# A change to a kernel

A Trainium2 kernel in raw Bass. Each change is traced through the code before it is run; then its result is given, and at the end why.

## The inputs

From the reference program:

~~~python
D_MODEL = 1024
BATCH = 1
SEQ = 512
DEPTH = 1
CHUNK = 64
Q_BLOCK = 128
EPS = 1e-6
DN_HEADS = 8
DN_DK = 128
DN_DV = 128
DN_CONV = 4
MLA_HEADS = 8
MLA_NOPE = 128
MLA_ROPE = 64
MLA_DV = 128
MLA_KV_RANK = 256
ROPE_THETA = 10000.0
D_FF = 2816
FFN_CONV = 3
DN_QK = DN_HEADS * DN_DK
DN_V = DN_HEADS * DN_DV
MLA_QD = MLA_HEADS * (MLA_NOPE + MLA_ROPE)
MLA_VD = MLA_HEADS * MLA_DV
IN_SPLITS = (DN_QK, DN_QK, DN_V, DN_V, DN_HEADS, DN_HEADS, MLA_QD, MLA_KV_RANK, MLA_ROPE, D_MODEL, D_MODEL)
D_IN = DN_QK * 2 + DN_V * 2 + DN_HEADS * 2 + MLA_QD + MLA_KV_RANK + MLA_ROPE + 2 * D_MODEL
HEAD_DIM = 64
RWKV_HEADS = 8
RWKV_WIDTH = RWKV_HEADS * HEAD_DIM
ATT_HEADS = 8
ATT_WIDTH = ATT_HEADS * HEAD_DIM
IDX_HEADS = 8
IDX_DIM = 64
DECAY_RANK = 64
AAA_RANK = 64
GATE_RANK = 128
MAX_TOPK = 256
D_FF_2 = ((8 * D_MODEL // 3 + 255) // 256) * 256
NORM_EPS = 1e-6
LNX_EPS = 64e-5
RWKV_COLS = 3 * RWKV_WIDTH + DECAY_RANK + AAA_RANK + GATE_RANK
ATT_COLS = 3 * ATT_WIDTH
def setup_inputs(seed=0):
    out = dict(first_inputs(seed))
    for name, value in second_inputs(seed + 1).items():
        if name != "x":
            out[name + "_2"] = value
    return out
def setup_inputs(seed=0):
    import zlib
    import numpy as np
    out = dict(_drawn_inputs(seed))
    spreads = {}
    factors = {'norm1_w': 7.674,
     'dn_norm_w': 8.0,
     'mla_kv_norm_w': 8.0,
     'mla_w_uk': 2.77,
     'mla_q_norm_w': 8.0,
     'mla_k_norm_w': 8.0,
     'norm2_w': 18.355,
     'ffn_conv_b': 25.565,
     'w_decay_up_2': 70.848,
     'k_k_2': 200.0,
     'k_a_2': 12.707,
     'lnx_g_2': 200.0,
     'lnx_b_2': 200.0,
     'norm1_g_2': 5.786,
     'w0_2': 26.568,
     'r_k_2': 6.86,
     'w_o_att_2': 23.841,
     'norm2_g_2': 64.0}
    for name, (base, spread) in spreads.items():
        noise = np.random.default_rng([zlib.crc32(name.encode()), seed]).standard_normal(out[name].shape)
        drawn = base * np.exp(spread * noise) if base else spread * noise
        out[name] = __import__('jax').numpy.asarray(drawn.astype(out[name].dtype))
    for name, factor in factors.items():
        out[name] = (out[name] * factor).astype(out[name].dtype)
    return out
~~~

## The kernel

This version passes the check below. Parts that the changes do not touch are left out, as marked.

~~~python
from contextlib import ExitStack
import numpy as np
import concourse.bass as bass
from concourse import mybir
F32 = mybir.dt.float32
F32R = mybir.dt.float32r
I32 = mybir.dt.int32
ALU = mybir.AluOpType
ACT = mybir.ActivationFunctionType
AX_X = mybir.AxisListType.X
P = 128
S = 512
D = 1024
KD = D // P
NT = S // P
H = 8
FF = 2816
NF = FF // P
HALF = H // 2
RANK = 256
ROPE = 64
N64 = 64
TOPK = 128
EPS = 1e-6
LNX_EPS = 64e-5
NEG = -1e30
LOW = -3e38
PANEL = 2048
RAW = 2
SPLIT = 2
ADA_BASE = (8, 16, 34, 42)
ADA_AFTER = (0, 1, 3, 4, 6, 7, 9, 10)
L2_AFTER = {4: 0, 6: 1, 8: 2, 10: 3}
class Jobs:
    def __init__(self):
        self.bank_of, self.use_of, self.last = {}, {}, {}
        self.banks, self.turns, self.uses = tuple(range(8)), {}, [0] * 8
        self.steps, self.open = 0, []
        self.panels, self.release = {}, []
    def begin(self, key):
        n = self.turns.get(self.banks, 0)
        self.turns[self.banks] = n + 1
        b = self.banks[n % len(self.banks)]
        self.bank_of[key], self.use_of[key] = b, self.uses[b]
        self.uses[b] += 1
        self.open.append(key)
    def end(self, key, part):
        if key is None:
            key = self.open.pop()
        elif key in self.open:
            self.open.remove(key)
        self.steps += 1
        self.last[key] = self.steps
        if part is not None:
            self.last[key + (part,)] = self.steps
    def panel(self, stage, i):
        if (stage, i) not in self.panels:
            self.panels[stage, i] = len(self.panels)
            self.release.append(0)
        return self.panels[stage, i]
class Counting:
    def wait_ge(self, *wanted):
        pass
    def then_inc(self, *told):
        pass
    def matmul(self, *operands, **marks):
        return self
# ... lines 68 to 88 left out
    wide = np.zeros((6, P, S), np.float32)
# ... lines 90 to 96 left out
    wide[3] = np.cos(ang)
    wide[4] = np.sin(ang)
    wide[5] = (np.arange(S) % 64 != 0)[None, :]
# ... lines 100 to 102 left out
COLS = [("one", 1), ("eps", 1), ("qscale", 1), ("lnx", 1), ("ln1024", 1), ("b_ada", 48), ("norm1", 8), ("conv", 96), ("dn_norm", 1),
# ... lines 104 to 107 left out
COL_AT, NCOLS = {}, 0
# ... lines 109 to 111 left out
GDN_BETWEEN = {1: [("kq", 0)], 2: [("kq", 1)], 3: [("kt", 0)], 4: [("kt", 1)], 5: [("vt", 0)], 6: [("vt", 1)]}
RW_BETWEEN = {1: [("vrow", 0), ("rn", 0)], 2: [("rn", 1)], 3: [("rb", 0), ("brow", 0)], 4: [("nv", 0), ("rb", 1)],
              5: [("rk", 0), ("rk", 1), ("krow", 0)]}
UNITS = [(h, qt) for h in range(H) for qt in range(NT)]
PANELS = [("qkv", 12), ("z", 4), ("mkv", 2), ("mq", 6), ("ukv", 2)]
PANELS += [(f"{what}{fb}", 2) for fb in range(2) for what in ("gate_dn", "y_dn", "gate_mla", "y_mla")]
PANELS += [("wo", 4), ("up", 22), ("down", 12), ("rkv", 6), ("wag", 1), ("ai", 3), ("aq", 4), ("av", 2), ("gate_a", 4), ("yr", 2),
# ... lines 119 to 123 left out
def build(nc, a):
    jobs = Jobs()
    last, panels, panel_release = jobs.last, jobs.panels, jobs.release
    def bank(name, i=0):
        return jobs.bank_of[name, i]
    def use(name, i=0):
        return jobs.use_of[name, i]
    with ExitStack() as ctx:
        def sb(name, shape, dt=F32):
            return ctx.enter_context(nc.sbuf_tensor(name, shape, dt))
        sems = {}
        def sem(name):
            if name not in sems:
                sems[name] = ctx.enter_context(nc.semaphore(name))
            return sems[name]
        with nc.sbuf_tensor("xT", [P, KD, S], F32) as xT:
# ... lines 140 to 143 left out
        W = sb("W", [P, SPLIT, 2, PANEL], F32R)
        with nc.sbuf_tensor("ar", [P, 50, S], F32) as ar:
# ... lines 146 to 148 left out
        wide = sb("wide", [P, 4, S])
# ... lines 150 to 160 left out
        ps = ctx.enter_context(nc.psum_tensor("ps", [P, 8, S], F32))
        def col(name, i=0, n=1):
            return cols[:, COL_AT[name] + i:COL_AT[name] + i + n]
        def const(name):
            return cm[:, CONST_128.index(name), :]
# ... lines 166 to 172 left out
        def pst(name, i=0):
            return ps[:, bank(name, i), :]
        split_before = {}
        def ahead(eng, name, i=0):
            if eng in split_before:
                split_before[eng](last[name, i])
        def filled(eng, name, i=0):
            ahead(eng, name, i)
            eng.wait_ge(pe_done, last[name, i])
        def read(name, i=0):
            return bank_read[bank(name, i)], use(name, i) + 1
        def emptied(eng, name, i=0):
            ahead(eng, name, i)
            eng.wait_ge(*read(name, i))
        def linker(eng, chain):
            n = [0]
            def link(ins, s=None, value=None):
                if s is None:
                    n[0] += 1
                    s, value = chain, n[0]
                ins.then_inc(s, 1)
                eng.wait_ge(s, value)
            return link
        def tile(i):
            return ar[:, i, :]
        def tileR(i):
            return arR[:, i, :]
        def parts_in(high, low):
            return lambda k: (tileR(high[k]), tileR(low[k]))
        def h_mix(k):
            return hH[:, k, :], xL[:, k, :]
        def h_ff(k):
            return hH[:, k, :], tileR(H_LOW + k)
        def pair(i, hf):
            return ar[:, i + hf, :].rearrange("p (h c) -> p h c", c=P)
        def heads(i, h):
            return ar[:, i + h // HALF, (h % HALF) * P:(h % HALF + 1) * P]
        Q0, K0, V0 = 0, 8, 16
        BASES = {"gdn": (26, 36, 38, 40, 42), "rw": (36, 38, 40, 42, 44)}
        DT, AM, ATT, KD_ROW, VB, QE, XTR, XX, MK, P1, EGB, VN, ST = 24, 26, 28, 30, 32, 34, 36, 38, 40, 42, 44, 48, 46
        RHS = DT
        LORA = 46
# ... lines 215 to 217 left out
        AQ, AK, QI, KI, AV, SEL, SCO, WORK, REL, OA, MERGE = 4, 8, 12, 16, 18, 22, 25, 28, (29, 17), 35, 42
        OM_MU, OM_KA, EC, WI, TOP8 = 0, 14, 24, 56, 88
        QN, QR, KN, KR, MV, CKV, KROPE, KRW = 24, 32, 36, 44, 0, 8, 10, 11
        MIX = 0
        H_LOW, G_HIGH, G_LOW, NG, G_REST = 42, 4, 20, 16, 36
        O_DN_HIGH, O_MLA_HIGH, MIX_HIGH = list(range(36, 44)), [32, 33, 34, 35, 44, 45, 46, 47], list(range(16, 24))
        CKV_HIGH, Y_HIGH, MERGE_HIGH = [12, 13], list(range(30, 34)), list(range(12, 20))
        def bh(x, n=P):
            return x.unsqueeze(2).to_broadcast([x.shape[0], x.shape[1], n])
        def bm(x, n=HALF):
            return x.unsqueeze(1).to_broadcast([x.shape[0], n, x.shape[1]])
        def heads4(name, i=0):
            return pst(name, i).rearrange("p (h c) -> p h c", c=P)
        AB_X, AB_A, AB_E, AB_B, G, GC, EGC, KDEC, BE, BETA, AB_R = range(11)
        def tok(which, t, lo=0, n=8):
            return sm4[:, which, t, lo:lo + n]
        RS_Q, RS_K = (15, 48, 44, 45), (15, 48, 12, 13)
        SPLIT_AT = {"ckv": 0, "o_dn": 2, "o_mla": 10, "mix": 18, "y_rw": 26, "o_dsa": 30, "merged": 34}
        def part_ready(which, name, k):
            return sem(f"operand_{which}"), SPLIT_AT[name] + k + 1
        def norm_step(what, name, i=0):
            n = int(name[3:]) - 1
            return sem(f"norm_{what}"), n + 1 if what in ("rstd", "added") else KD * n + i + 1
        T_OF = {"rms1": 25, "rms2": 10, "rms3": 34, "rms4": 10}
        def tensor_program(pe, te, counting):
            mm, turn = te.matmul, te.transpose
            def begin(name, i=0):
                if counting:
                    jobs.begin((name, i))
                if use(name, i):
                    pe.wait_ge(bank_read[bank(name, i)], use(name, i))
            def end(ins, job=None, part=None):
                if counting:
                    jobs.end(job, part)
                ins.then_inc(pe_done, 1)
            def done_with(stage, i):
                if counting:
                    panel_release[panels[stage, i]] = jobs.steps
            def panel(stage, i=0, width=256):
                n = jobs.panel(stage, i)
                pe.wait_ge(panel_low, n + 1)
                return [W[:, n % SPLIT, j, :].rearrange("p (k c) -> p k c", c=width) for j in range(2)]
            def product(out, lhs, rhs, first, final):
                mm(out, lhs[0], rhs[0], start=first, stop=False)
                mm(out, lhs[0], rhs[1], start=False, stop=False)
                return mm(out, lhs[1], rhs[0], start=False, stop=final)
            def project(stage, src, jobs, ready=None, kt=KD, per=2, i0=0):
                for i in range(i0, i0 + jobs):
                    w = panel(stage, i // per, PANEL // kt)
                    begin(stage, i)
                    for k in range(kt):
                        if ready and i == 0:
                            pe.wait_ge(*ready(k))
                        ins = product(pst(stage, i), [x[:, k, (i % per) * P:(i % per + 1) * P] for x in w], src(k), k == 0, k == kt - 1)
                    end(ins)
                    done_with(stage, i // per)
            def narrow_product(name, n, count):
                pe.wait_ge(sem("narrow"), count)
                begin(name)
                for k in range(KD):
                    ins = product(pst(name)[0:n, :], [narrow[:, j, k * n:(k + 1) * n] for j in range(2)], h_mix(k), k == 0, k == KD - 1)
                end(ins)
            def narrow_turn(name, src, n):
                emptied(pe, name)
                begin(f"{name}_turn")
                for t in range(NT):
                    ins = turn(pst(f"{name}_turn")[:, t * n:(t + 1) * n], src[0:n, t * P:(t + 1) * P], const("ident")[0:n, 0:n])
                end(ins)
            def tokens(x, t):
                return [part[:, t * P:(t + 1) * P] for part in x]
            def column_sums(name, i, squares, waits=(), sel="ones"):
                begin(name, i)
                for k, sq in enumerate(squares):
                    if k < len(waits):
                        pe.wait_ge(*waits[k])
                    ins = mm(pst(name, i), sel[k] if isinstance(sel, list) else const(sel), sq,
                             start=(k == 0), stop=(k == len(squares) - 1))
                end(ins)
            def inverse(name, t, levels, between, job):
                am, xtr, xx, mk, p1 = BASES[name]
                for hf in range(2):
# ... lines 299 to 329 left out
                                ins = mm(heads4((name, "x", t, lv, hf))[:, h, :], pair(xtr, hf)[:, h, :], pair(p1, hf)[:, h, :],
                                         start=True, stop=True)
                            end(ins)
            def attention(name, units, score, value, smt, ptt):
                n = len(units)
                for u in range(n + 3):
                    if u < n:
                        h, qt = units[u]
                        begin((name, "scores", u))
                        end(score(pst((name, "scores", u))[:, 0:(qt + 1) * P], h, qt))
                    if 2 <= u < n + 2:
                        h, qt = units[u - 2]
                        pe.wait_ge(sem(f"{name}_probs"), u - 1)
                        begin((name, "turn", u - 2))
                        for kt in range(qt + 1):
                            ins = turn(pst((name, "turn", u - 2))[:, kt * P:(kt + 1) * P],
                                                      tile(smt[(u - 2) % 4])[:, kt * P:(kt + 1) * P], const("ident"))
                        end(ins)
                    if u >= 3:
                        h, qt = units[u - 3]
                        emptied(pe, (name, "turn", u - 3))
                        begin((name, "values", u - 3))
                        for kt in range(qt + 1):
                            out, lhs = value(pst((name, "values", u - 3)), h, kt)
                            ins = mm(out, lhs, tile(ptt[(u - 3) % 2])[:, kt * P:(kt + 1) * P], start=(kt == 0), stop=(kt == qt))
                        end(ins)
            def feed_forward(sfx, norm):
                project("up" + sfx, h_ff, 44, lambda k: norm_step("low", norm, k))
                for p in range(4):
                    jobs = (2 * p, 2 * p + 1)
                    for s in range(3):
                        w = panel("down" + sfx, 3 * p + s)
                        nk = min(8, NF - 8 * s)
                        if p == 0:
                            pe.wait_ge(sem("gated_low" + sfx), min(8 * s + 8, NF))
                        for m, i in enumerate(jobs):
                            if s == 0:
                                begin("down" + sfx, i)
                            for k in range(nk):
                                kk = 8 * s + k
                                g = (tileR(G_HIGH + kk), tileR(G_LOW + kk)) if kk < NG else (hH[:, kk - NG, :], tileR(G_REST + kk - NG))
                                ins = product(pst("down" + sfx, i), [x[:, k, m * P:(m + 1) * P] for x in w], g, kk == 0, kk == NF - 1)
                            end(ins, ("down" + sfx, i), s)
                        done_with("down" + sfx, 3 * p + s)
            def block_1():
# ... lines 375 to 413 left out
                def gdn_job(what, t, hf):
                    c = slice(t * P, (t + 1) * P)
                    begin((what, t, hf))
                    for h in range(hf * HALF, (hf + 1) * HALF):
                        out = heads4((what, t, hf))[:, h % HALF, :]
                        if what in ("kk", "kq"):
                            ins = mm(out, tile(K0 + h)[:, c], tile((K0 if what == "kk" else Q0) + h)[:, c], start=True, stop=True)
                        else:
                            ins = turn(out, tile((K0 if what == "kt" else V0) + h)[:, c], const("ident"))
                    end(ins)
# ... lines 424 to 487 left out
                latent = parts_in(CKV_HIGH, [CKV, CKV + 1])
                pe.wait_ge(*part_ready("low", "ckv", 1))
                for h in range(H):
                    begin("uk", h)
# ... lines 492 to 514 left out
                emptied(pe, "mv", 7)
                def score(out, h, qt):
                    if qt == 0:
                        pe.wait_ge(sem("k_scaled"), h + 1)
                    b = slice(64 * (h % 2), 64 * (h % 2) + 64)
                    mm(out, tile(QN + h)[:, qt * P:(qt + 1) * P], tile(KN + h)[:, 0:(qt + 1) * P], start=True, stop=False)
                    return mm(out, tile(QR + h // 2)[b, qt * P:(qt + 1) * P], tile(KR + h // 2)[b, 0:(qt + 1) * P],
                              start=False, stop=True)
                def value(out, h, kt):
                    return out[:, 0:P], ar[:, MV + 2 * kt + h // 4, (h % 4) * P:(h % 4 + 1) * P]
                project("gate_dn0", h_mix, 2)
# ... lines 526 to 537 left out
            def head64(x, h):
                return x[64 * (h % 2):64 * (h % 2) + 64]
            def block_2():
# ... lines 541 to 667 left out
                emptied(pe, "av", 3)
                def score(out, h, qt):
                    return mm(out, head64(tile(AQ + h // 2), h)[:, qt * P:(qt + 1) * P], head64(tile(AK + h // 2), h)[:, 0:(qt + 1) * P],
                              start=True, stop=True)
                def value(out, h, kt):
                    return head64(out, h)[:, 0:P], tile(AV + kt)[:, h * 64:(h + 1) * 64]
                attention("dsa", UNITS, score, value, (30, 31, 32, 29), (33, 34))
                project("gate_b", h_mix, 8)
                project("ya", parts_in(Y_HIGH, range(OA, OA + 4)), 8, lambda k: part_ready("low", "o_dsa", k), kt=4, per=4)
                project("wout", parts_in(MERGE_HIGH, range(MERGE, MERGE + 8)), 8, lambda k: part_ready("low", "merged", k))
                column_sums("rms4", 0, [tile(i) for i in (0, 6, 7)],
                            [norm_step("added", "rms4"), norm_step("squares", "rms4", 6), norm_step("squares", "rms4", 7)])
# ... lines 680 to 688 left out
        def _(sp):
            sp.dma_start(cols[:], a["cols"]).then_inc(cols_in, 16)
            sp.dma_start(cT[:], a["cT"]).then_inc(cols_in, 16)
            def load_ada(i):
                if i >= 4:
                    sp.wait_ge(sem("ada_used"), i - 2)
                b = i if i < 4 else 2 + i % 2
                sp.dma_start(ar[:, ADA_BASE[b]:ADA_BASE[b] + 8, :], a["ada"][i]).then_inc(ada_in[b], 16)
# ... lines 697 to 703 left out
            for (stage, i), n in panels.items():
                if n >= RAW:
                    sp.wait_ge(panel_low, n - RAW + 1)
                sp.dma_start(raw[:, n % RAW, :], a["panels"][PANEL_AT[stage] + i]).then_inc(panel_in[n % RAW], 16)
                if n == 1:
                    sp.dma_start(wab[:], a["wab"]).then_inc(ab_in, 16)
                    sp.dma_start(wide[:], a["wide"]).then_inc(sem("wide_in"), 16)
                    sp.dma_start(trig[:, 0, :].bitcast(I32), a["posb"]).then_inc(pos_in, 16)
                if n in ada_loads:
# ... lines 713 to 724 left out
                if (stage, i) == ("wout", 0):
                    sp.wait_ge(sem("x_kept"), 16)
                    sp.wait_ge(pe_done, last["gate_b", 7])
                    sp.dma_start(xT[:], a["out"]).then_inc(sem("x3_in"), 16)
            for i in range(0, KD, 2):
# ... lines 730 to 733 left out
        def _(pe):
            tensor_program(pe, nc.tensor, False)
        @block.scalar
        def _(act):
            link = linker(act, sem("act_chain"))
            af = nc.scalar.activation
            highs = [0]
            def split(value):
                while highs[0] < len(panel_release):
                    n = highs[0]
                    if n >= SPLIT:
                        if panel_release[n - SPLIT] > value:
                            break
                        act.wait_ge(pe_done, panel_release[n - SPLIT])
                    highs[0] += 1
                    act.wait_ge(panel_in[n % RAW], 16 * (n // RAW + 1))
                    link(nc.scalar.copy(W[:, n % SPLIT, 0, :], raw[:, n % RAW, :]), panel_high, n + 1)
            def high(dst, src, done, value):
                link(nc.scalar.copy(dst, src), done, value)
            def high_input(name, shift=None):
                for i in range(KD):
                    act.wait_ge(*norm_step("scaled", name, i))
                    if shift is None:
                        high(hH[:, i, :], tile(T_OF[name] + i % 4), *norm_step("high", name, i))
                    else:
                        link(af(hH[:, i, :], tile(T_OF[name] + i % 4), ACT.Identity, bias=shift(i)), *norm_step("high", name, i))
            def high_gated(sfx, i):
                if i < NG:
                    emptied(act, "up" + sfx, 4 * (i // 2) + 2 + i % 2)
                    high(tileR(G_HIGH + i), tile(i % 4), sem("gated_high" + sfx), i + 1)
            def high_rest(sfx):
                for i in range(NG, NF):
                    if i == NG:
                        filled(act, "up" + sfx, 43)
                    emptied(act, "up" + sfx, 4 * (i // 2) + 2 + i % 2)
                    high(hH[:, i - NG, :], tile(G_REST + i - NG), sem("gated_high" + sfx), i + 1)
            def squares(name, base, k=KD):
                for i in range(k):
                    link(af(tile(base + i), xT[:, i, :], ACT.Square), *norm_step("squares", name, i))
            def rstd(job, i, tmp, out, scale, done, value, bias="eps", power_bias=0.0):
                filled(act, job, i)
                link(af(tmp, pst(job, i), ACT.Ln, bias=col(bias), scale=scale), *read(job, i))
                link(af(out, tmp, ACT.Exp, bias=power_bias, scale=-0.5), done, value)
            def logarithm_next():
                link(af(st[:, 60:61], col("one"), ACT.Ln))
            def rstds(job, jobs, tiles, scale, done, used=None, bias="eps", power_bias=0.0):
                for i in jobs:
                    filled(act, job, i)
                    if used and i >= len(tiles):
                        act.wait_ge(used, i - len(tiles) + 1)
                    out = tile(tiles[i % len(tiles)])
                    link(af(out, pst(job, i), ACT.Ln, bias=col(bias), scale=scale), *read(job, i))
                for i in jobs:
                    out = tile(tiles[i % len(tiles)])
                    link(af(out, out, ACT.Exp, bias=power_bias, scale=-0.5), done, i + 1)
            def inverse(name, t, levels):
# ... lines 790 to 793 left out
                for lv in range(1, levels):
# ... lines 795 to 797 left out
                    if name == "rw":
                        for what, dst in (("vrow", VROW), ("brow", BROW), ("krow", KROW), ("nv", NVT)):
                            if (what, 0) in RW_BETWEEN[lv]:
                                filled(act, (what, t, 0))
                                link(nc.scalar.copy(tile(dst), pst((what, t, 0))), *read((what, t, 0)))
            def attention(name, units, scale, smt, ptt, out):
                n = len(units)
                for u in range(n + 3):
                    if u < n:
                        h, qt = units[u]
                        w = (qt + 1) * P
                        act.wait_ge(sem(f"{name}_peak"), u + 1)
                        link(af(tile(smt[u % 4])[:, 0:w], tile(smt[u % 4])[:, 0:w], ACT.Exp, bias=st[:, u % 4:u % 4 + 1],
                                scale=scale, accum_out=st[:, 4 + u % 4:5 + u % 4]), sem(f"{name}_exp"), u + 1)
                    if 2 <= u < n + 2:
                        h, qt = units[u - 2]
                        w = (qt + 1) * P
                        filled(act, (name, "turn", u - 2))
                        if u >= 4:
                            filled(act, (name, "values", u - 4))
                        link(nc.scalar.copy(tile(ptt[(u - 2) % 2])[:, 0:w], pst((name, "turn", u - 2))[:, 0:w]), *read((name, "turn", u - 2)))
                    if u >= 3:
                        h, qt = units[u - 3]
                        filled(act, (name, "values", u - 3))
                        dst, src = out(h, qt, pst((name, "values", u - 3)))
                        link(nc.scalar.copy(dst, src), *read((name, "values", u - 3)))
            def gelu(sfx):
                for p in range(11):
                    for i in (2 * p, 2 * p + 1):
                        emptied(act, "up" + sfx, 4 * p + i % 2)
                        link(af(tile(i % 4), tile(i % 4), ACT.Gelu), sem("gelu" + sfx), i + 1)
                    for i in (2 * p, 2 * p + 1):
                        high_gated(sfx, i)
                high_rest(sfx)
# ... lines 832 to 898 left out
                            high(tileR(CKV_HIGH[k]), tile(CKV + k), *part_ready("high", "ckv", k))
# ... lines 900 to 920 left out
                    high(tileR(O_DN_HIGH[h]), tile(V0 + h), *part_ready("high", "o_dn", h))
                for h in range(H):
                    high(tileR(O_MLA_HIGH[h]), tile(QN + h), *part_ready("high", "o_mla", h))
# ... lines 924 to 939 left out
                    high(tileR(MIX_HIGH[i]), tile(MIX + i), *part_ready("high", "mix", i))
# ... lines 941 to 947 left out
            def block_2():
# ... lines 949 to 1003 left out
                    high(tileR(Y_HIGH[p]), tile(RHO + p), *part_ready("high", "y_rw", p))
# ... lines 1005 to 1021 left out
                for m in range(8):
                    filled(act, "gate_a", m)
                    link(af(tile(MERGE + m), pst("gate_a", m), ACT.Sigmoid), *read("gate_a", m))
                attention("dsa", UNITS, 64 ** -0.5, (30, 31, 32, 29), (33, 34),
                          lambda h, qt, src: (tile(OA + h // 2)[64 * (h % 2):64 * (h % 2) + 64, qt * P:(qt + 1) * P],
                                              src[64 * (h % 2):64 * (h % 2) + 64, 0:P]))
                for p in range(4):
                    high(tileR(Y_HIGH[p]), tile(OA + p), *part_ready("high", "o_dsa", p))
                for m in range(8):
                    filled(act, "gate_b", m)
                    link(af(tile(AQ + m), pst("gate_b", m), ACT.Sigmoid), *read("gate_b", m))
                for m in range(8):
                    ahead(act, "ya", m)
                    act.wait_ge(sem("merged"), m + 1)
                    high(tileR(MERGE_HIGH[m]), tile(MERGE + m), *part_ready("high", "merged", m))
                for i in range(KD):
# ... lines 1038 to 1061 left out
        def _(dve):
            link = linker(dve, sem("dve_chain"))
            v = nc.vector
            tt, ts, stt = v.tensor_tensor, v.tensor_scalar, v.scalar_tensor_tensor
            def low(dst, src, high_part):
                return tt(dst, src, high_part.bitcast(F32), ALU.subtract)
            def lows(name, high_tiles, base):
                for k, t in enumerate(high_tiles):
                    dve.wait_ge(*part_ready("high", name, k))
                    link(low(tileR(base + k), tile(base + k), tileR(t)), *part_ready("low", name, k))
            def normed(name, rs, scale, shift, dst, kept=None):
                dve.wait_ge(*norm_step("rstd", name))
                for i in range(KD + 2):
                    if i < KD:
                        link(stt(tile(T_OF[name] + i % 4), xT[:, i, :], scale(i), rs, ALU.mult, ALU.mult), *norm_step("scaled", name, i))
                    if i >= 2:
                        j = i - 2
                        dve.wait_ge(*norm_step("high", name, j))
                        if kept and j == 0:
                            dve.wait_ge(*kept)
                        t, h = tile(T_OF[name] + j % 4), hH[:, j, :]
                        if shift is None:
                            link(low(dst(j), t, h), *norm_step("low", name, j))
                        else:
                            link(stt(dst(j), t, shift(j), h.bitcast(F32), ALU.add, ALU.subtract), *norm_step("low", name, j))
            def causal_conv(job, i, out, taps, done, value, bias=None):
                src = pst(job, i)
                n = len(taps)
                link(ts(out, src, taps[-1], bias, ALU.mult, ALU.add if bias is not None else ALU.bypass))
                for j in range(1, n):
                    ins = stt(out[:, j:S], src[:, 0:S - j], taps[n - 1 - j], out[:, j:S], ALU.mult, ALU.add)
                    if j < n - 1:
                        link(ins)
                    else:
                        link(ins, *read(job, i))
            def inverse(name, t, levels, between, job):
                am, xtr, xx, mk, p1 = BASES[name]
                for hf in range(2):
                    dve.wait_ge(sem(f"{name}_masked0"), 2 * t + hf + 1)
                    link(tt(pair(xtr, hf), bm(const("ident")), pair(mk, hf), ALU.subtract), sem(f"{name}_xt0"), 2 * t + hf + 1)
                for lv in range(1, levels):
                    for hf in range(2):
# ... lines 1104 to 1107 left out
                        if lv < levels - 1:
                            link(tt(pair(xx, hf), pair(xx, hf), heads4((name, "x", t, lv, hf)), ALU.subtract), *read((name, "x", t, lv, hf)))
                    for what, hf in between[lv]:
                        job(what, t, hf)
            def attention(name, units, scale, smt, bias, before=None):
                n = len(units)
                for u in range(n + 1):
                    if u < n:
                        h, qt = units[u]
                        w = (qt + 1) * P
                        if before:
                            before(u)
                        filled(dve, (name, "scores", u))
                        if u >= 4:
                            filled(dve, (name, "turn", u - 4))
                        link(v.tensor_tensor_reduce(out=tile(smt[u % 4])[:, 0:w], in0=pst((name, "scores", u))[:, 0:w], in1=bias(qt),
                                                    scale=1.0, scalar=LOW, op0=ALU.add, op1=ALU.max,
                                                    accum_out=st[:, 8 + u % 4:9 + u % 4]), *read((name, "scores", u)))
                        link(ts(st[:, u % 4:u % 4 + 1], st[:, 8 + u % 4:9 + u % 4], -scale, None, ALU.mult), sem(f"{name}_peak"), u + 1)
                    if u >= 1:
                        h, qt = units[u - 1]
                        w = (qt + 1) * P
                        dve.wait_ge(sem(f"{name}_exp"), u)
                        r = st[:, 12 + (u - 1) % 4:13 + (u - 1) % 4]
                        link(v.reciprocal(r, st[:, 4 + (u - 1) % 4:5 + (u - 1) % 4]))
                        link(ts(tile(smt[(u - 1) % 4])[:, 0:w], tile(smt[(u - 1) % 4])[:, 0:w], r, None, ALU.mult), sem(f"{name}_probs"), u)
            def gated_up(sfx, conv):
                for p in range(11):
                    for j in range(2):
                        i, job = 2 * p + j, 4 * p + j
                        filled(dve, "up" + sfx, job)
                        if i >= 4:
                            dve.wait_ge(sem("gated_low" + sfx), min(i - 3, NG))
                        conv(job, i, tile(i % 4))
                    for j in range(2):
                        i, job = 2 * p + j, 4 * p + 2 + j
                        filled(dve, "up" + sfx, job)
                        dve.wait_ge(sem("gelu" + sfx), i + 1)
                        link(tt(tile(i % 4) if i < NG else tile(G_REST + i - NG), tile(i % 4), pst("up" + sfx, job), ALU.mult), *read("up" + sfx, job))
            def tell(s, value):
                link(v.memset(st[:, 63:64], 0.0), s, value)
            def rope(dst, src, job, i, tmp):
                filled(dve, job, i)
                link(tt(tmp, pst(job, i), trig[:, 1, :], ALU.mult), *read(job, i))
                link(tt(dst, src, trig[:, 0, :], ALU.mult))
                link(tt(dst, dst, tmp, ALU.add))
# ... lines 1154 to 1156 left out
                def ada_products(i):
                    b = i if i < 4 else 2 + i % 2
                    dve.wait_ge(ada_in[b], 16 if i < 4 else 16 * (i // 2))
                    if i >= 3:
                        filled(dve, "ada", i - 2)
                    acc = tile(32 + i % 2)
                    link(ts(acc, tile(ADA_BASE[b]), st[:, 0:1], None, ALU.mult))
                    for k in range(1, KD):
                        ins = stt(acc, tile(ADA_BASE[b] + k), st[:, k:k + 1], acc, ALU.mult, ALU.add)
                        if k < KD - 1:
                            link(ins)
                    link(ins, sem("ada_used"), i)
                def ada_out(i):
                    filled(dve, "ada", i)
                    link(tt(modT[:, 4 * i:4 * i + 4], pst("ada", i)[:, 0:4], col("b_ada", 4 * i, 4), ALU.add), *read("ada", i))
# ... lines 1172 to 1179 left out
                def unit_heads(g):
                    for i in range(4 * g, 4 * g + 4):
                        dve.wait_ge(sem("l2_rstd"), i + 1)
                        link(tt(tile(Q0 + i), tile(Q0 + i), tile(28 + i % 4), ALU.mult), sem("qk_normed"), i + 1)
# ... lines 1184 to 1216 left out
                def gdn_job(what, t, hf):
                    h0 = hf * HALF
                    filled(dve, (what, t, hf))
                    dst, factor = {"kq": (ATT, pair(DT, hf)), "kt": (KD_ROW, bh(tok(KDEC, t, h0, 4))), "vt": (VB, bh(tok(BETA, t, h0, 4)))}[what]
                    link(tt(pair(dst, hf), heads4((what, t, hf)), factor, ALU.mult), *read((what, t, hf)))
# ... lines 1222 to 1310 left out
                def conv(job, i, dst):
                    causal_conv("up", job, dst, [col("fconv", 3 * i + j) for j in range(3)], None, None, bias=col("fbias", i))
# ... lines 1313 to 1317 left out
            def block_2():
# ... lines 1319 to 1352 left out
                def rw_job(what, t, par):
                    if what in ("rn", "rb", "rk"):
                        dst, mask = {"rn": (NTR, "strict64"), "rb": (BRT, "incl64"), "rk": (KRT, "incl64")}[what]
                        filled(dve, (what, t, par))
                        link(tt(pair(dst, par), heads4((what, t, par)), bm(const(mask)), ALU.mult), *read((what, t, par)))
# ... lines 1358 to 1420 left out
                for m in range(8):
                    filled(dve, "yr", m)
                    emptied(dve, "gate_a", m)
                    link(tt(tile(MERGE + m), tile(MERGE + m), pst("yr", m), ALU.mult), *read("yr", m))
                attention("dsa", UNITS, 64 ** -0.5, (30, 31, 32, 29),
                          lambda qt: tile(SEL + qt - 1)[:, 0:(qt + 1) * P] if qt else wide[:, 1, S - P:S])
                lows("o_dsa", Y_HIGH, OA)
                for m in range(8):
                    filled(dve, "ya", m)
                    emptied(dve, "gate_b", m)
                    link(tt(tile(AQ + m), tile(AQ + m), pst("ya", m), ALU.mult), *read("ya", m))
                    link(tt(tile(MERGE + m), tile(MERGE + m), tile(AQ + m), ALU.add), sem("merged"), m + 1)
                lows("merged", MERGE_HIGH, MERGE)
                dve.wait_ge(sem("x3_in"), 16)
                for i in range(KD):
# ... lines 1436 to 1453 left out
        def _(pool):
# ... lines 1455 to 1457 left out
            lows = [0]
            def split(value):
                while lows[0] < len(panel_release):
                    n = lows[0]
                    if n >= SPLIT and panel_release[n - SPLIT] > value:
                        break
                    lows[0] += 1
                    pool.wait_ge(panel_high, n + 1)
                    link(tt(W[:, n % SPLIT, 1, :], raw[:, n % RAW, :], W[:, n % SPLIT, 0, :].bitcast(F32), ALU.subtract), panel_low, n + 1)
            split_before[pool] = split
            def add_squares(name, base, stage=None):
                for i in range(1, KD - 2):
                    if stage:
                        ahead(pool, stage, i)
                    pool.wait_ge(*norm_step("squares", name, i))
                    ins = tt(tile(base), tile(base), tile(base + i), ALU.add)
                    if i < KD - 3:
                        link(ins)
                    else:
                        link(ins, *norm_step("added", name))
            def low_gated(sfx):
                for i in range(NF):
                    ahead(pool, "up" + sfx, 43 if i >= NG else 4 * (i // 2) + 2 + i % 2)
                    pool.wait_ge(sem("gated_high" + sfx), i + 1)
                    if i < NG:
                        link(tt(tileR(G_LOW + i), tile(i % 4), tileR(G_HIGH + i).bitcast(F32), ALU.subtract), sem("gated_low" + sfx), i + 1)
                    else:
                        rest = G_REST + i - NG
                        link(tt(tileR(rest), tile(rest), hH[:, i - NG, :].bitcast(F32), ALU.subtract), sem("gated_low" + sfx), i + 1)
# ... lines 1487 to 1556 left out
_T = 2 * np.pi
TURN = [201.0 / 32.0]
# ... lines 1559 to 1561 left out
PI_IN = float(np.nextafter(np.float32(np.pi), np.float32(0)))
def _panels(w, width=256, size=PANEL):
    out = []
    kt = w.shape[0] // P
    per = size // width
    for n in range(0, w.shape[1], width):
        for k in range(0, kt, per):
            part = w[k * P:min(kt, k + per) * P, n:n + width]
            x = np.zeros((P, per, width), w.dtype)
            x[:, :part.shape[0] // P, :part.shape[1]] = part.reshape(-1, P, part.shape[1]).transpose(1, 0, 2)
            out.append(x.reshape(P, size))
    return out
def _col(v):
    return np.asarray(v).reshape(-1, P).T
def _row(v):
    return np.broadcast_to(np.asarray(v).reshape(1, -1), (P, np.asarray(v).size))
def _pairs(w, n):
    k = w.shape[0]
    return w.reshape(k, 2, n // 256, 256).transpose(0, 2, 1, 3).reshape(k, 2 * n)
# ... lines 1581 to 1598 left out
    cm, wide, inv = constants()
# ... lines 1600 to 1634 left out
def kernel(**inputs):
    import concourse.bacc as bacc
    from concourse.bass_utils import run_bass_kernel_spmd
    arrays = lay_out(inputs)
    nc = bacc.Bacc("TRN2", target_bir_lowering=False, num_devices=1)
    aps = {n: nc.dram_tensor(n + "_dram", x.shape, mybir.dt.from_np(x.dtype), kind="ExternalInput").ap() for n, x in arrays.items()}
    aps["out"] = nc.dram_tensor("out_dram", (P, KD, S), F32, kind="ExternalOutput").ap()
    build(nc, aps)
    r = run_bass_kernel_spmd(nc, [{n + "_dram": x for n, x in arrays.items()}], core_ids=[0])
    y = r.results[0]["out_dram"]
    return np.ascontiguousarray(y.transpose(1, 0, 2).reshape(D, S).T).reshape(1, S, D)
~~~

## The check

Each version is built for the chip and then run in the instruction-level simulator with its race detector on. The run must end, and the outputs must be finite and agree with the reference within bounds. A version can fail by a data race, a semaphore race, a deadlock, NaN or inf, wrong values, a read of memory that it has not written, or a refusal by the build. The simulator fills memory that was never written with NaN and refuses most reads of bytes that still belong to an earlier tile.

## Change 1, to the kernel above

~~~diff
--- before.py
+++ after.py
@@ -34,13 +34,13 @@
 class Jobs:
     def __init__(self):
         self.bank_of, self.use_of, self.last = {}, {}, {}
-        self.banks, self.turns, self.uses = tuple(range(8)), {}, [0] * 8
+        self.turns, self.uses = {}, [0] * 8
         self.steps, self.open = 0, []
         self.panels, self.release = {}, []
-    def begin(self, key):
-        n = self.turns.get(self.banks, 0)
-        self.turns[self.banks] = n + 1
-        b = self.banks[n % len(self.banks)]
+    def begin(self, key, banks):
+        n = self.turns.get(banks, 0)
+        self.turns[banks] = n + 1
+        b = banks[n % len(banks)]
         self.bank_of[key], self.use_of[key] = b, self.uses[b]
         self.uses[b] += 1
         self.open.append(key)
@@ -112,6 +112,7 @@
 GDN_BETWEEN = {1: [("kq", 0)], 2: [("kq", 1)], 3: [("kt", 0)], 4: [("kt", 1)], 5: [("vt", 0)], 6: [("vt", 1)]}
 RW_BETWEEN = {1: [("vrow", 0), ("rn", 0)], 2: [("rn", 1)], 3: [("rb", 0), ("brow", 0)], 4: [("nv", 0), ("rb", 1)],
               5: [("rk", 0), ("rk", 1), ("krow", 0)]}
+ALL_BANKS, CHAIN_BANKS, DENSE_BANKS = tuple(range(8)), tuple(range(6)), (6, 7)
 UNITS = [(h, qt) for h in range(H) for qt in range(NT)]
 PANELS = [("qkv", 12), ("z", 4), ("mkv", 2), ("mq", 6), ("ukv", 2)]
 PANELS += [(f"{what}{fb}", 2) for fb in range(2) for what in ("gate_dn", "y_dn", "gate_mla", "y_mla")]
@@ -222,6 +223,7 @@
         H_LOW, G_HIGH, G_LOW, NG, G_REST = 42, 4, 20, 16, 36
         O_DN_HIGH, O_MLA_HIGH, MIX_HIGH = list(range(36, 44)), [32, 33, 34, 35, 44, 45, 46, 47], list(range(16, 24))
         CKV_HIGH, Y_HIGH, MERGE_HIGH = [12, 13], list(range(30, 34)), list(range(12, 20))
+        GB, OA_HIGH = (0, 1, 2, 3, 25, 26, 27, 28), list(range(AQ, AQ + 4))
         def bh(x, n=P):
             return x.unsqueeze(2).to_broadcast([x.shape[0], x.shape[1], n])
         def bm(x, n=HALF):
@@ -241,9 +243,9 @@
         T_OF = {"rms1": 25, "rms2": 10, "rms3": 34, "rms4": 10}
         def tensor_program(pe, te, counting):
             mm, turn = te.matmul, te.transpose
-            def begin(name, i=0):
+            def begin(name, i=0, banks=ALL_BANKS):
                 if counting:
-                    jobs.begin((name, i))
+                    jobs.begin((name, i), banks)
                 if use(name, i):
                     pe.wait_ge(bank_read[bank(name, i)], use(name, i))
             def end(ins, job=None, part=None):
@@ -271,6 +273,16 @@
                         ins = product(pst(stage, i), [x[:, k, (i % per) * P:(i % per + 1) * P] for x in w], src(k), k == 0, k == kt - 1)
                     end(ins)
                     done_with(stage, i // per)
+            def woven(stage, src, count):
+                for i in range(count):
+                    w = panel(stage, i // 2)
+                    begin(stage, i, DENSE_BANKS)
+                    for k in range(KD):
+                        ins = product(pst(stage, i), [x[:, k, (i % 2) * P:(i % 2 + 1) * P] for x in w], src(k), k == 0, k == KD - 1)
+                        if k == KD - 1:
+                            end(ins)
+                            done_with(stage, i // 2)
+                        yield
             def narrow_product(name, n, count):
                 pe.wait_ge(sem("narrow"), count)
                 begin(name)
@@ -330,17 +342,20 @@
                                 ins = mm(heads4((name, "x", t, lv, hf))[:, h, :], pair(xtr, hf)[:, h, :], pair(p1, hf)[:, h, :],
                                          start=True, stop=True)
                             end(ins)
-            def attention(name, units, score, value, smt, ptt):
+            def attention(name, units, score, value, smt, ptt, dense=None):
                 n = len(units)
+                banks = CHAIN_BANKS if dense else ALL_BANKS
                 for u in range(n + 3):
                     if u < n:
                         h, qt = units[u]
-                        begin((name, "scores", u))
+                        begin((name, "scores", u), banks=banks)
                         end(score(pst((name, "scores", u))[:, 0:(qt + 1) * P], h, qt))
+                        for _ in range(2 if dense else 0):
+                            next(dense, None)
                     if 2 <= u < n + 2:
                         h, qt = units[u - 2]
                         pe.wait_ge(sem(f"{name}_probs"), u - 1)
-                        begin((name, "turn", u - 2))
+                        begin((name, "turn", u - 2), banks=banks)
                         for kt in range(qt + 1):
                             ins = turn(pst((name, "turn", u - 2))[:, kt * P:(kt + 1) * P],
                                                       tile(smt[(u - 2) % 4])[:, kt * P:(kt + 1) * P], const("ident"))
@@ -348,11 +363,13 @@
                     if u >= 3:
                         h, qt = units[u - 3]
                         emptied(pe, (name, "turn", u - 3))
-                        begin((name, "values", u - 3))
+                        begin((name, "values", u - 3), banks=banks)
                         for kt in range(qt + 1):
                             out, lhs = value(pst((name, "values", u - 3)), h, kt)
                             ins = mm(out, lhs, tile(ptt[(u - 3) % 2])[:, kt * P:(kt + 1) * P], start=(kt == 0), stop=(kt == qt))
                         end(ins)
+                for _ in dense or ():
+                    pass
             def feed_forward(sfx, norm):
                 project("up" + sfx, h_ff, 44, lambda k: norm_step("low", norm, k))
                 for p in range(4):
@@ -671,9 +688,8 @@
                               start=True, stop=True)
                 def value(out, h, kt):
                     return head64(out, h)[:, 0:P], tile(AV + kt)[:, h * 64:(h + 1) * 64]
-                attention("dsa", UNITS, score, value, (30, 31, 32, 29), (33, 34))
-                project("gate_b", h_mix, 8)
-                project("ya", parts_in(Y_HIGH, range(OA, OA + 4)), 8, lambda k: part_ready("low", "o_dsa", k), kt=4, per=4)
+                attention("dsa", UNITS, score, value, (30, 31, 32, 29), (33, 34), woven("gate_b", h_mix, 8))
+                project("ya", parts_in(OA_HIGH, range(OA, OA + 4)), 8, lambda k: part_ready("low", "o_dsa", k), kt=4, per=4)
                 project("wout", parts_in(MERGE_HIGH, range(MERGE, MERGE + 8)), 8, lambda k: part_ready("low", "merged", k))
                 column_sums("rms4", 0, [tile(i) for i in (0, 6, 7)],
                             [norm_step("added", "rms4"), norm_step("squares", "rms4", 6), norm_step("squares", "rms4", 7)])
@@ -800,7 +816,7 @@
                             if (what, 0) in RW_BETWEEN[lv]:
                                 filled(act, (what, t, 0))
                                 link(nc.scalar.copy(tile(dst), pst((what, t, 0))), *read((what, t, 0)))
-            def attention(name, units, scale, smt, ptt, out):
+            def attention(name, units, scale, smt, ptt, out, between=None):
                 n = len(units)
                 for u in range(n + 3):
                     if u < n:
@@ -821,6 +837,8 @@
                         filled(act, (name, "values", u - 3))
                         dst, src = out(h, qt, pst((name, "values", u - 3)))
                         link(nc.scalar.copy(dst, src), *read((name, "values", u - 3)))
+                    if between:
+                        between(u)
             def gelu(sfx):
                 for p in range(11):
                     for i in (2 * p, 2 * p + 1):
@@ -1022,14 +1040,19 @@
                 for m in range(8):
                     filled(act, "gate_a", m)
                     link(af(tile(MERGE + m), pst("gate_a", m), ACT.Sigmoid), *read("gate_a", m))
+                def dsa_between(u):
+                    if u in (10, 18, 26, 34):
+                        p = u // 8 - 1
+                        high(tileR(OA_HIGH[p]), tile(OA + p), *part_ready("high", "o_dsa", p))
+                    if u in range(4, 33, 4):
+                        m = u // 4 - 1
+                        filled(act, "gate_b", m)
+                        link(nc.scalar.copy(tile(GB[m]), pst("gate_b", m)), *read("gate_b", m))
                 attention("dsa", UNITS, 64 ** -0.5, (30, 31, 32, 29), (33, 34),
                           lambda h, qt, src: (tile(OA + h // 2)[64 * (h % 2):64 * (h % 2) + 64, qt * P:(qt + 1) * P],
-                                              src[64 * (h % 2):64 * (h % 2) + 64, 0:P]))
-                for p in range(4):
-                    high(tileR(Y_HIGH[p]), tile(OA + p), *part_ready("high", "o_dsa", p))
+                                              src[64 * (h % 2):64 * (h % 2) + 64, 0:P]), dsa_between)
                 for m in range(8):
-                    filled(act, "gate_b", m)
-                    link(af(tile(AQ + m), pst("gate_b", m), ACT.Sigmoid), *read("gate_b", m))
+                    link(af(tile(GB[m]), tile(GB[m]), ACT.Sigmoid), sem("gate_b_ready"), m + 1)
                 for m in range(8):
                     ahead(act, "ya", m)
                     act.wait_ge(sem("merged"), m + 1)
@@ -1065,10 +1088,12 @@
             tt, ts, stt = v.tensor_tensor, v.tensor_scalar, v.scalar_tensor_tensor
             def low(dst, src, high_part):
                 return tt(dst, src, high_part.bitcast(F32), ALU.subtract)
+            def low_part(name, k, t, base):
+                dve.wait_ge(*part_ready("high", name, k))
+                link(low(tileR(base + k), tile(base + k), tileR(t)), *part_ready("low", name, k))
             def lows(name, high_tiles, base):
                 for k, t in enumerate(high_tiles):
-                    dve.wait_ge(*part_ready("high", name, k))
-                    link(low(tileR(base + k), tile(base + k), tileR(t)), *part_ready("low", name, k))
+                    low_part(name, k, t, base)
             def normed(name, rs, scale, shift, dst, kept=None):
                 dve.wait_ge(*norm_step("rstd", name))
                 for i in range(KD + 2):
@@ -1109,14 +1134,12 @@
                             link(tt(pair(xx, hf), pair(xx, hf), heads4((name, "x", t, lv, hf)), ALU.subtract), *read((name, "x", t, lv, hf)))
                     for what, hf in between[lv]:
                         job(what, t, hf)
-            def attention(name, units, scale, smt, bias, before=None):
+            def attention(name, units, scale, smt, bias, between=None):
                 n = len(units)
                 for u in range(n + 1):
                     if u < n:
                         h, qt = units[u]
                         w = (qt + 1) * P
-                        if before:
-                            before(u)
                         filled(dve, (name, "scores", u))
                         if u >= 4:
                             filled(dve, (name, "turn", u - 4))
@@ -1131,6 +1154,8 @@
                         r = st[:, 12 + (u - 1) % 4:13 + (u - 1) % 4]
                         link(v.reciprocal(r, st[:, 4 + (u - 1) % 4:5 + (u - 1) % 4]))
                         link(ts(tile(smt[(u - 1) % 4])[:, 0:w], tile(smt[(u - 1) % 4])[:, 0:w], r, None, ALU.mult), sem(f"{name}_probs"), u)
+                    if between:
+                        between(u)
             def gated_up(sfx, conv):
                 for p in range(11):
                     for j in range(2):
@@ -1422,14 +1447,18 @@
                     filled(dve, "yr", m)
                     emptied(dve, "gate_a", m)
                     link(tt(tile(MERGE + m), tile(MERGE + m), pst("yr", m), ALU.mult), *read("yr", m))
+                def dsa_between(u):
+                    if u in (12, 20, 28):
+                        p = u // 8 - 1
+                        low_part("o_dsa", p, OA_HIGH[p], OA)
                 attention("dsa", UNITS, 64 ** -0.5, (30, 31, 32, 29),
-                          lambda qt: tile(SEL + qt - 1)[:, 0:(qt + 1) * P] if qt else wide[:, 1, S - P:S])
-                lows("o_dsa", Y_HIGH, OA)
+                          lambda qt: tile(SEL + qt - 1)[:, 0:(qt + 1) * P] if qt else wide[:, 1, S - P:S], dsa_between)
+                low_part("o_dsa", 3, OA_HIGH[3], OA)
                 for m in range(8):
                     filled(dve, "ya", m)
-                    emptied(dve, "gate_b", m)
-                    link(tt(tile(AQ + m), tile(AQ + m), pst("ya", m), ALU.mult), *read("ya", m))
-                    link(tt(tile(MERGE + m), tile(MERGE + m), tile(AQ + m), ALU.add), sem("merged"), m + 1)
+                    dve.wait_ge(sem("gate_b_ready"), m + 1)
+                    link(tt(tile(GB[m]), tile(GB[m]), pst("ya", m), ALU.mult), *read("ya", m))
+                    link(tt(tile(MERGE + m), tile(MERGE + m), tile(GB[m]), ALU.add), sem("merged"), m + 1)
                 lows("merged", MERGE_HIGH, MERGE)
                 dve.wait_ge(sem("x3_in"), 16)
                 for i in range(KD):
~~~

### Trace

1. The diff, hunk by hunk.
   - `Jobs.begin` takes a bank tuple, with one turn counter per tuple. `uses` stays per bank.
   - New constants: `CHAIN_BANKS` 0–5, `DENSE_BANKS` 6–7, `GB` = tiles 0–3 and 25–28, `OA_HIGH` = tiles 4–7.
   - `woven` is a generator of 64 steps (8 jobs × 8 k) for `gate_b`.
   - PE `attention` pulls two steps after each `scores` job. `gate_b` moves into the dsa attention, and `ya` reads `OA_HIGH`.
   - ACT `attention` gains `between`. It does the high copies at u = 10, 18, 26, 34 and copies `gate_b` to `GB` at u = 4..32. The sigmoids follow under `gate_b_ready`.
   - DVE: `low_part` is factored out, `before` becomes `between` at the end of the trip, lows run at u = 12, 20, 28, and the merge reads `GB`.

2. Bank accounting. `end` without a key does `self.open.pop()`, while a woven job stays open across yields. With `gate_b` 0 open, scores 1 pushes and pops itself, and turn and values do the same. At chunk 7 only `gate_b` 0 is open, so the pop takes the right key. Use numbers are per bank, and `begin` waits for `bank_read[b] >= use`, so a change of tuple keeps the count consistent. This closes.

3. PSUM accumulation across yields. `gate_b` 0 holds bank 6 over trips 0–3, while attention uses banks 0–5. The Trainium skill (PSUM) limits what a first matmul clears to its own bank. Other groups therefore cannot clear the bits of bank 6 or 7. This closes.

4. Reuse of the dense banks. Job m starts at PE trip 4m and ends in trip 4m+3. ACT copies it at u = 4(m+1). Job 2 starts at trip 8 in bank 6, and job 0 is read at the end of ACT trip 4. Trip 4 needs values 1, already issued in PE trip 4. Job 7 ends at trip 31 and is read at u = 32. The bank wait closes this.

5. Do the high copies overwrite live `AQ` tiles? `AQ+0` serves heads 0 and 1, units 0–7. At u = 10 ACT has passed `dsa_peak` 11, which follows scores 10, so those reads are finished. `OA+0` gets its last piece from values 7, copied at u−3 = 7 in the same trip, before `between`. For p = 3, u = 34 is the last trip of range(35), and values 31 is copied there. DVE lows at 12, 20 and 28 give p = 0, 1, 2; p = 3 comes after the loop. `low_part` waits for the high value first, and `ya` waits for each low value. This closes.

6. `GB`. ACT writes tile 0 at u = 4 and tile 28 at u = 32, and the sigmoids raise `gate_b_ready` to m+1. DVE waits for that before its multiply, which replaces the removed `emptied` on `gate_b`. `SCO` begins at 25 and `WORK` at 28. The printed `yr` loop and dsa attention on DVE run in order, and `dsa_peak` puts ACT behind them. The top-k lines are left out. All operands are SBUF or PSUM on ACT and DVE, which is legal.

7. Who supplies `gate_b`'s weights in time? `woven` begins with `w = panel(stage, i // 2)`, and `panel` does `pe.wait_ge(panel_low, n + 1)`. The PE now meets that wait right after scores 0, before scores 1. `panel_low` comes from Pool, which waits for `panel_high`, which ACT raises only inside `split(value)`. `split` runs on ACT through `ahead`, called by `filled` and `emptied`, and stops at `if panel_release[n - SPLIT] > value: break`.

8. ACT calls near that point. The last ones before attention are `filled(act, "gate_a", m)`, largest value `last["gate_a", 7]`. In attention, trip 0 waits only for `dsa_peak` 1. Trip 1 waits only for `dsa_peak` 2. The first `filled` is under `if 2 <= u`, in trip 2. `between(0)` and `between(1)` do nothing. So panel N−2, whose slot the first `gate_b` panel, N, takes, must be released by `last["gate_a", 7]` or N is not split before ACT waits for peak 2.

9. What is `panel_release[N - 2]`? `PANELS` lists `gate_a` with 4 and `yr` with 2 in succession. The PE's project lines for them are left out. If `yr` directly precedes attention, N−2 is the first `yr` panel, released after `yr` 3 (per=4, kt=4 packing). Is `yr` 3 after `gate_a` 7? DVE does `filled(dve, "yr", m)` then `emptied(dve, "gate_a", m)` before reading `yr` m. A whole `yr` stage issued first would occupy all eight banks unread, `gate_a` 0 could not begin, and the passing code would hang. So with whole-stage projections `gate_a` comes first, and release[N−2] > `last["gate_a", 7]`: `split` breaks before N. An earlier ACT call with a larger value cannot be assumed, since eight unread `gate_a` jobs would fill every bank.

10. The cycle, followed through. PE issues scores 0 and stops at `panel_low >= N + 1`. DVE raises `dsa_peak` to 1, ACT does exp 0, and ACT trip 1 waits for `dsa_peak >= 2`. DVE trip 1 waits in `filled` for scores 1. PE cannot issue scores 1 until ACT splits panel N, and ACT does that only at the trip-2 `filled`, behind its wait. Pool cannot help, since it waits for `panel_high`. Before the change PE ran scores 1 and 2 without a panel, so ACT reached trip 2 and split N there.

11. Later panels. N+1 is needed at trip 8 and would be split at ACT trip 2. N+2, also needed in `gate_b`, needs the release of N, by job 1 at trip 7, and is split at ACT's turn 5 call. Only the first panel is exposed.

12. Renaming `before`. The MLA DVE call is left out. If it passed a callback, its place in the trip would shift. No printed line decides it.

13. Weighing. Banks, tile reuse, `GB` and lows all close. The first panel wait in step 10 forms a cycle on every schedule, given the `gate_a`-then-`yr` order, which the bank counts and `PANELS` support although the project lines are left out. The forecast is a hang soon after scores 0 of the dsa attention.

Verdict before the run: it deadlocks (chance of passing: 23 in 100).

### Result

The version deadlocked.

~~~text
DeadlockException: Deadlock detected!
simulate(): machine quiescent with 11 timeline(s) still parked — deadlock:
  Core 0: PL waits for ACT, ACT waits for DVE, DVE waits for PE, PE waits for PL.
  Core 0: PL is stuck at I-20507 (TensorTensor, kernel.py:1495): panel_high (Sem111) is 102 and must be >= 103. ACT I-14714 (TensorCopy, kernel.py:766) would add 1, but comes 4 instructions after I-14707, where ACT is stuck; 43 more instructions would add to it.
  Core 0: ACT is stuck at I-14707 (Activation, kernel.py:826): dsa_peak (Sem207) is 1 and must be >= 2. DVE I-18947 (TensorScalarPtr, kernel.py:1149) would add 1, but comes 2 instructions after I-18945, where DVE is stuck; 30 more instructions would add to it.
  Core 0: DVE is stuck at I-18945 (CustomDveAnt, kernel.py:1146): pe_done (Sem100) is 894 and must be >= 895. PE I-9634 (Matmult, kernel.py:687) would add 1, but comes 7 instructions after I-9626, where PE is stuck; 188 more instructions would add to it.
  Core 0: PE is stuck at I-9626 (EventSemaphore,
~~~

## Trying a fix

Step 10 found this cycle. `panel_high` 102 of 103 makes N panel 102; ACT needs `dsa_peak` 2, DVE `pe_done` 895, PE the low half. ACT must split N before attention. The value of `scores` 0 covers every earlier release, whatever the left-out project lines are.

~~~diff
--- before.py
+++ after.py
@@ -1041,4 +1041,5 @@
                     filled(act, "gate_a", m)
                     link(af(tile(MERGE + m), pst("gate_a", m), ACT.Sigmoid), *read("gate_a", m))
+                ahead(act, ("dsa", "scores", 0))
                 def dsa_between(u):
                     if u in (10, 18, 26, 34):
~~~

Panels N and N+1 wait only for releases before `scores` 0, so ACT can split both before its first peak wait. Later panels are released in trips 7, 15, 23 and 31 and split at the turn calls there. Pool already waits for N. The new risk is that the early split waits for jobs before attention; ACT has by then emptied `gate_a`. Left-out tile uses and a race hidden by the hang keep some doubt. Chance of passing: 86 in 100.

The patched version passed the check.

The run confirms that one split call ahead of the loop breaks the ring and that no second fault follows in the simulator; it was not run on a chip. The patch cures the fault. The weave stays, but exp 0 now stands behind two panel copies and their loads. "Later panels are released in trips 7, 15, 23 and 31" is wrong: those are the releases of N to N+3, which free the slots for N+2 to N+5.

## Why change 1 failed

The code's own waits decide the case: a call that prepares a panel must not stand behind a wait that needs this panel consumed. Before the change, scores 1 and 2 needed no panel, so ACT reached the `filled` call of trip 2 and split the first `gate_b` panel there. A chip would hang as well: the Trainium skill (Debugging Trainium Hangs) lists unsatisfiable semaphore waits as a cause (not run).

The trace in hindsight. The forecast of a hang was right, and steps 7 to 10 decided it. Step 9 inferred `gate_a` before `yr` and the `yr` packing, whose project lines are left out. The `PANELS` counts through `yr` sum to 102, so the first `gate_b` panel is number 102. The sum does not give the order of the panels before it, but that 102 stayed unsplit fits panel 100 being a `yr` panel, released after `gate_a` 7. Step 7 took ACT's entry in `split_before` from left-out lines; the effect of the repair bears it out. The patched version adds one call before the loop, which splits N and N+1. Its pass agrees with step 11 that N+2 and N+3 need no added call, but does not test N+1 by itself. Step 12's doubt about the left-out MLA call is settled for the simulator, since the patched version keeps the renamed argument.

To carry over. When work that needs a streamed panel is woven into a pipelined loop, check that the engine preparing the panel reaches its preparing call before any wait that depends on the consumer getting past that panel. Test the loop's first trips, where guarded calls such as those under `if 2 <= u` do not run yet.
